# A change to a kernel

A Trainium2 kernel in Tile. Each change is traced through the code before it is run; then its result is given, and at the end why.

## The inputs

From the reference program:

~~~python
D_MODEL = 2048
BATCH = 1
SEQ = 256
DEPTH = 1
DEC_BATCH = 8
DEC_SEQ = 8
PAST_LEN = 2048
PAGE_SIZE = 128
D_A = D_MODEL // 2
CHUNK = 128
SGU_GROUPS = 8
SGU_HEAD = D_A // SGU_GROUPS
D_B = D_MODEL // 2
CONV_WIDTH = 31
N_MEM = 256
N_MEM_HEADS = 4
D_C = D_MODEL // 2
MEM_HEAD_DIM = D_C // N_MEM_HEADS
N_BRANCH = 3
D_FF = 4 * D_MODEL
N_IN = 2 * D_A + 2 * D_B + D_C + N_BRANCH * D_MODEL
SPLITS = [D_A, 2 * D_A, 2 * D_A + D_B, 2 * D_A + 2 * D_B, 2 * D_A + 2 * D_B + D_C]
EPS = 1e-6
kernel_name = "gated_parallel_sgu_conformer_memattn_decoder_step"
_first_inputs = setup_inputs
_narrow_inputs = setup_inputs
~~~

The reference program's inputs, by name, type and shape:

~~~text
x_prompt: float32 [1, 256, 2048]
x_sample: float32 [8, 8, 2048]
mem_prompt: float32 [1, 256, 2048]
cache_mem_k: float32 [1, 8, 256, 4, 256]
cache_mem_v: float32 [1, 8, 256, 4, 256]
state_conv: float32 [1, 8, 30, 1024]
attn_norm_g: float32 [1, 2048]
w_in: float32 [1, 2048, 11264]
b_gate: float32 [1, 6144]
sgu_ln_g: float32 [1, 1024]
sgu_ln_b: float32 [1, 1024]
sgu_w: float32 [1, 8, 128, 128]
sgu_b: float32 [1, 8, 128]
w_a_out: float32 [1, 1024, 2048]
conv_w: float32 [1, 31, 1024]
conv_b: float32 [1, 1024]
conv_ln_g: float32 [1, 1024]
conv_ln_b: float32 [1, 1024]
w_b_out: float32 [1, 1024, 2048]
mem_norm_g: float32 [1, 2048]
w_mem_kv: float32 [1, 2048, 2048]
w_c_out: float32 [1, 1024, 2048]
w_o: float32 [1, 2048, 2048]
mlp_norm_g: float32 [1, 2048]
w_up: float32 [1, 2048, 8192]
w_down: float32 [1, 8192, 2048]
final_norm_g: float32 [2048]
~~~

## The kernel

This version passes the check below. Parts that the changes do not touch are left out, as marked.

~~~python
from collections import defaultdict
from contextlib import ExitStack
import concourse.bass as bass
import concourse.tile as tile
from concourse import mybir
from concourse.masks import make_identity
from concourse._compat import with_exitstack
F32 = mybir.dt.float32
F32R = mybir.dt.float32r
AF = mybir.ActivationFunctionType
ALU = mybir.AluOpType
AX = mybir.AxisListType
D = 2048
NP, NS, NT = 256, 64, 320
DEPTH_LOAD = 4
RAW_BUFS = 3
DEPTH_SPLIT = 2
EPS = 1e-6
CONV_PACE = 0.75
WARM = 5
class PacedVector:
    HALF = ("tensor_scalar", "tensor_copy")
    def __init__(self, engine):
        self.engine = engine
        self.spent = 0.0
    def __getattr__(self, name):
        fn = getattr(self.engine, name)
        def call(*args, **kw):
            out = kw["out"] if "out" in kw else args[0]
            n = out.size() // out.partition_size()
            self.spent += 0.08 + n * (0.0006 if name in self.HALF else 0.00105)
            return fn(*args, **kw)
        return call
@with_exitstack
def decoder_step_kernel(
    ctx: ExitStack,
    tc: tile.TileContext,
    x_prompt, x_sample, mem_prompt, cache_k, cache_v, state_conv,
    attn_g, w_in, b_gate, sgu_ln_g, sgu_ln_b, sgu_w, sgu_b, w_a_out,
    conv_w, conv_b, conv_ln_g, conv_ln_b, w_b_out, mem_g, w_kv,
    w_c_out, w_o, mlp_g, w_up, w_down, final_g,
    y_prompt, y_sample, out_k, out_v, out_hist_p, out_hist_s, out_chunk_v,
):
    nc = tc.nc
    V = PacedVector(nc.vector)
    pool = ctx.enter_context(tc.tile_pool(name="sb", bufs=1))
    psum = ctx.enter_context(tc.tile_pool(name="ps", bufs=1, space=bass.MemoryType.PSUM))
    counter = [0]
    def sb(shape, tag, dt=F32, bufs=1, name=None):
        counter[0] += 1
        return pool.tile(shape, dt, tag=tag, name=f"{name or tag}_{counter[0]}", bufs=bufs)
    def ps_main(shape):
        counter[0] += 1
        return psum.tile(shape, F32, tag="main", name=f"acc_{counter[0]}", bufs=6)
    def ps_misc(shape):
        counter[0] += 1
        return psum.tile(shape, F32, tag="misc", name=f"misc_{counter[0]}", bufs=2)
    def tmp():
        return sb([128, NT], "tr", bufs=3)
    def f32(ap):
        return ap.bitcast(F32)
    def split(hi, lo, src):
        nc.scalar.activation(hi, src, AF.Copy)
        V.tensor_tensor(out=lo, in0=src, in1=f32(hi), op=ALU.subtract)
    def split_scaled(hi, lo, src, g):
        nc.scalar.activation(hi, src, AF.Copy, scale=g)
        V.scalar_tensor_tensor(
            out=lo, in0=src, scalar=g, in1=f32(hi), op0=ALU.mult, op1=ALU.subtract
        )
    delayed = []
    clock = [0]
    def after(n, fn):
        delayed.append((clock[0] + n, fn))
    def run_delayed():
        clock[0] += 1
        due = [d for d in delayed if d[0] <= clock[0]]
        for d in due:
            delayed.remove(d)
            d[1]()
    def newton(r, v, t):
        V.tensor_tensor(out=t, in0=r, in1=r, op=ALU.mult)
        V.tensor_tensor(out=t, in0=t, in1=v, op=ALU.mult)
        V.tensor_scalar(t, t, -0.5, 1.5, op0=ALU.mult, op1=ALU.add)
        V.tensor_tensor(out=r, in0=r, in1=t, op=ALU.mult)
    def flush():
        while delayed:
            delayed.pop(0)[1]()
    def rstd_chain(v, r, t, sums, scale, then=None, gap=1, between=()):
        V.tensor_scalar(v, sums, scale, EPS, op0=ALU.mult, op1=ALU.add)
        def root():
            nc.scalar.activation(r, v, AF.Sqrt)
        def invert():
            V.reciprocal(r, r)
        def refine():
            newton(r, v, t())
            if then:
                then()
        for k, fn in enumerate((root, invert, refine)):
            if gap:
                after((k + 1) * gap, fn)
            else:
                fn()
                for other in between[k:k + 1]:
                    other()
    def rstd_row(v, sums, scale):
        r = sb([128, NT], "rstd")
        rstd_chain(v, r, tmp, sums, scale)
        return r
    def rstd_col(sums, scale, n=1, then=None, gap=1, between=()):
        c = sb([128, 3, 4], "rs", bufs=2)
        v, t, r = c[:, 0, :n], c[:, 1, :n], c[:, 2, :n]
        rstd_chain(v, r, lambda: t, sums, scale, then, gap, between)
        return r
    groups = []
    def add_group(src, k0, nk, n0, kind, key):
        groups.append(dict(src=src, k0=k0, nk=nk, n0=n0, kind=kind, key=key))
    win = w_in[0]
    for n in range(2):
        add_group(win, 0, 16, 3072 + 512 * n, "T", ("glu_b", n))
        add_group(win, 0, 16, 2048 + 512 * n, "T", ("glu_a", n))
    for n in range(2):
        add_group(win, 0, 16, 4096 + 512 * n, "T", ("q", n))
    for n in range(4):
        add_group(w_kv[0], 0, 16, 512 * n, "N", ("kv", n))
    for n in range(4):
        add_group(win, 0, 16, 9216 + 512 * n, "T", ("gC", n))
    for n in range(2):
        add_group(win, 0, 16, 512 * n, "T", ("u", n))
    for n in range(2):
        add_group(win, 0, 16, 1024 + 512 * n, "T", ("v", n))
    for n in range(4):
        add_group(w_c_out[0], 0, 8, 512 * n, "T", ("wC", n))
    for n in range(4):
        add_group(win, 0, 16, 5120 + 512 * n, "T", ("gA", n))
        add_group(w_a_out[0], 0, 8, 512 * n, "T", ("wA", n))
    for n in range(4):
        add_group(win, 0, 16, 7168 + 512 * n, "T", ("gB", n))
        add_group(w_b_out[0], 0, 8, 512 * n, "T", ("wB", n))
    for n in range(4):
        add_group(w_o[0], 0, 16, 512 * n, "T", ("wo", n))
    for f in range(4):
        for n in range(4):
            add_group(w_up[0], 0, 16, 2048 * f + 512 * n, "T", ("up", 4 * f + n))
        for n in range(4):
            add_group(w_down[0], 16 * f, 16, 512 * n, "T", ("down", 4 * f + n))
    halves = []
    first = {}
    for g in groups:
        first[g["key"]] = len(halves)
        for h in range(g["nk"] // 2):
            halves.append((g, h))
    NH = len(halves)
# ... lines 153 to 155 left out
    def pieces(j):
        return (slice(0, 1), slice(1, 2)) if j == 0 else (slice(0, 2),)
    def load_to(i):
        while issued[0] <= min(i, NH - 1):
            j = issued[0]
            g, h = halves[j]
            t = sb([128, 2, 512], "wraw", bufs=RAW_BUFS, name="wraw")
            r0 = (g["k0"] + 2 * h) * 128
            src = g["src"][r0:r0 + 256, g["n0"]:g["n0"] + 512].rearrange("(k p) n -> p k n", p=128)
            for ks in pieces(j):
                nc.sync.dma_start(t[:, ks], src[:, ks])
            raws[j] = t
            issued[0] += 1
    def columns(j, k):
        raw, tiles = parts[j][1][:, k], [p[:, k] for p in parts[j][::2]]
        if halves[j][0]["key"][0] == "q":
            raw = raw.rearrange("p (i j) -> p j i", j=2)
            tiles = [p.rearrange("p (j i) -> p j i", j=2) for p in tiles]
        return [raw] + tiles
    def split_part(j, k):
        g, h = halves[j]
        t, hi = columns(j, k)[:2]
        nc.scalar.activation(hi, t, AF.Copy, scale=col("attn_g", 2 * h + k))
    def residue_part(j, k):
        g, h = halves[j]
        t, hi, lo = columns(j, k)
        V.scalar_tensor_tensor(
            out=lo, in0=t, scalar=col("attn_g", 2 * h + k), in1=f32(hi),
            op0=ALU.mult, op1=ALU.subtract,
        )
    def split_alloc(j):
        hi = sb([128, 2, 512], "whi", F32R, bufs=3, name="whi")
        parts[j] = [hi, raws.pop(j)]
    def residue_alloc(j):
        parts[j].append(sb([128, 2, 512], "wlo", F32R, bufs=3, name="wlo"))
    def split_to(i):
        while issued[1] <= min(i, NH - 1):
            j = issued[1]
            issued[1] += 1
            split_alloc(j)
            if halves[j][0]["src"] is win:
                for k in range(2):
                    split_part(j, k)
            else:
                nc.scalar.activation(parts[j][0], parts[j][1], AF.Copy)
    def residue_to(i):
        while issued[2] <= min(i, NH - 1):
            j = issued[2]
            issued[2] += 1
            residue_alloc(j)
            if halves[j][0]["src"] is win:
                for k in range(2):
                    residue_part(j, k)
            else:
                hi, t, lo = parts[j]
                V.tensor_tensor(out=lo, in0=t, in1=f32(hi), op=ALU.subtract)
    side = defaultdict(list)
    def spread(lo, hi, steps):
        slots = [i for i in range(lo, hi) if not ends[i]] or [lo]
        for s, fn in enumerate(steps):
            side[slots[s * len(slots) // len(steps)]].append(fn)
    def later(at, fn):
        side[at].append(fn)
    S = {}
    def prologue():
        rest = sb([104, 128], "tr", bufs=3, name="vrows")
        S["rest"] = rest
        ag = sb([16, 128], "tr", bufs=3, name="agrows")
        nc.sync.dma_start(ag, attn_g[0].rearrange("(r c) -> r c", c=128))
        xn = sb([128, 2, D], "T1", name="xn")
        xs = sb([64, D], "T2", name="xs")
        xp_v = x_prompt[0].rearrange("(t p) d -> p t d", p=128)
        xs_v = x_sample.rearrange("b s d -> (b s) d")
        def x_load(c0, w):
            cs = slice(c0, c0 + w)
            nc.sync.dma_start(xn[:, :, cs], xp_v[:, :, cs])
            nc.sync.dma_start(xs[:, cs], xs_v[:, cs])
        S["x_load"] = x_load
        for j, (c0, w) in enumerate(((0, 256), (256, 256), (512, 512))):
# ... lines 235 to 249 left out
        S["col"] = {"attn_g": 104}
        for name, src, n in (
            ("mlp_g", mlp_g, 16), ("mem_g", mem_g, 16), ("b_gate", b_gate, 48),
            ("conv_b", conv_b, 8), ("conv_ln_g", conv_ln_g, 8), ("conv_ln_b", conv_ln_b, 8),
        ):
            nc.gpsimd.dma_start(rest[r0:r0 + n, :], src[0].rearrange("(r c) -> r c", c=128))
            S["col"][name] = r0
            r0 += n
# ... lines 258 to 274 left out
    def x_in_step(m):
        pt = ps_misc([128, 512])
        for a, p, c0 in S["toks"]:
            nc.tensor.transpose(
                pt[:, c0:c0 + p], a[:, 128 * m:128 * (m + 1)], S["ident"][:p, :p]
            )
        split(S["hh"][:, m], S["hl"][:, m], pt[:, :NT])
    def early_steps():
        ident = S["ident"]
        ss = {}
        def vec_step():
            vp = ps_misc([128, 512])
            nc.tensor.transpose(vp[:, :104], S["rest"], ident[:104, :104])
            nc.scalar.activation(S["vecs"][:, :104], vp[:, :104], AF.Copy)
            mask = sb([128, 4], "rowmask")
            V.tensor_reduce(
                mask, ident.rearrange("p (h b s) -> p b h s", h=4, b=4), axis=AX.XY, op=ALU.add
            )
            S["mask"] = mask
        def sq_step(c, i):
            a, p, c0 = S["toks"][i]
            d = sb([128, 512], "at", bufs=3)
            nc.scalar.activation(
                d[:p], a[:, 512 * c:512 * (c + 1)], AF.Square, accum_out=S["xss"][:p, i, c:c + 1]
            )
        def rstd_step():
            tot = sb([128, 3], "xst3")
            V.tensor_reduce(tot, S["xss"], axis=AX.X, op=ALU.add)
            ss["r"] = rstd_col(tot, 1.0 / D, 3, spread_step)
        def spread_step():
            for i, (a, p, c0) in enumerate(S["toks"]):
                b = ss[i] = sb([128, 128], "at", bufs=3)
                V.tensor_copy(b[:p], ss["r"][:p, i:i + 1].to_broadcast([p, 128]))
        def row_step():
            pr = ps_misc([128, 512])
            for i, (a, p, c0) in enumerate(S["toks"]):
                nc.tensor.matmul(pr[:, c0:c0 + p], ss[i][:p], ident[:p, :p], start=True, stop=True)
            S["rstd1"] = sb([128, NT], "rstd1")
            nc.scalar.activation(S["rstd1"], pr[:, :NT], AF.Copy)
# ... lines 314 to 317 left out
    def col(name, i):
        c = S["col"][name] + i
        return S["vecs"][:, c:c + 1]
    def conv_setup():
# ... lines 322 to 327 left out
        for g in range(2):
            nc.sync.dma_start(
                hist[:, g], state_conv[0, 4 * g:4 * g + 4].rearrange("b t c -> (b t) c")
            )
        nc.sync.dma_start(cwn, conv_w[0])
        nc.sync.dma_start(out_hist_s[0, :, 0:14, :], state_conv[0, :, 8:22, :])
        for t in cx:
            nc.gpsimd.memset(t[:, :, 0:30], 0.0)
        cw = sb([128, 8, 31], "cw")
        S["cw"] = cw
        steps = []
        def cw_step():
            p = ps_misc([128, 8, 64])
            for ct in range(8):
                nc.tensor.transpose(
                    p[:, ct, :31], cwn[:, 128 * ct:128 * (ct + 1)], ident[:31, :31]
                )
            nc.scalar.activation(cw, p[:, :, :31], AF.Copy)
        steps.append(cw_step)
        def hist_step(ct):
            p = ps_misc([128, 2, 256])
            for g in range(2):
                nc.tensor.transpose(
                    p[:, g, :120], hist[:, g, 128 * ct:128 * (ct + 1)], ident[:120, :120]
                )
            dst = cx[ct // 4][:, ct % 4, 286:590].rearrange("p (b w) -> p b w", w=38)
            for g in range(2):
                nc.scalar.activation(
                    dst[:, 4 * g:4 * g + 4, 0:30],
                    p[:, g, :120].rearrange("p (b t) -> p b t", t=30), AF.Copy,
                )
# ... lines 359 to 361 left out
    def cx_of(ct):
        return S["cx"][ct // 4][:, ct % 4]
    def conv_step(ct, w):
# ... lines 365 to 368 left out
        wc = S["cw"][:, ct, w:w + 1]
        for out, src in ((o, c[:, w:w + NP]), (os_, cs[:, :, w:w + 8])):
            if w == 0:
                V.tensor_scalar(out, src, wc, col("conv_b", ct), op0=ALU.mult, op1=ALU.add)
            else:
                V.scalar_tensor_tensor(
                    out=out, in0=src, scalar=wc, in1=out, op0=ALU.mult, op1=ALU.add
                )
    def conv_state_steps():
        ident = S["ident"]
        steps = []
        def prompt(g):
            p = ps_misc([128, 4, 128])
            for i in range(4):
                nc.tensor.transpose(p[:, i], cx_of(4 * g + i)[:, 158:286], ident)
            t = sb([128, 512], "at", bufs=3)
            nc.scalar.activation(t, p.rearrange("p a b -> p (a b)"), AF.Copy)
            nc.gpsimd.dma_start(out_hist_p[0, 0, :, 512 * g:512 * (g + 1)], t[98:128, :])
        def sample(g):
            p = ps_misc([128, 4, 128])
            d = sb([128, 4, 128], "at", bufs=3)
            for i in range(4):
                c = cx_of(4 * g + i)[:, 286:590].rearrange("p (b w) -> p b w", w=38)
# ... lines 392 to 394 left out
            for i in range(4):
                nc.tensor.transpose(p[:, i], d[:, i], ident)
            t = sb([128, 512], "at", bufs=3)
            nc.scalar.activation(t, p.rearrange("p a b -> p (a b)"), AF.Copy)
            for b in range(8):
# ... lines 400 to 406 left out
    def conv_ln_steps():
        dc = S["dc"]
        steps = []
        st = {}
        def sum_step(c0, c1):
            if c0 == 1:
                st["acc"] = sb([128, NT], "lnacc", name="lnacc")
                V.tensor_tensor(out=st["acc"], in0=dc[:, 0], in1=dc[:, 1], op=ALU.add)
                c0 = 2
            for c in range(c0, c1):
                V.tensor_tensor(out=st["acc"], in0=st["acc"], in1=dc[:, c], op=ALU.add)
        steps.append(lambda: sum_step(1, 4))
        steps.append(lambda: sum_step(4, 8))
        def mean_step():
            st["m"] = ps_misc([128, 512])
            nc.tensor.matmul(st["m"][:, :NT], S["ones"], st["acc"], start=True, stop=True)
            for c in range(4):
                V.tensor_tensor(out=dc[:, c], in0=dc[:, c], in1=st["m"][:, :NT], op=ALU.subtract)
        def mean2_step():
            for c in range(4, 8):
                V.tensor_tensor(out=dc[:, c], in0=dc[:, c], in1=st["m"][:, :NT], op=ALU.subtract)
        steps += [mean_step, mean2_step]
        def sq_step(c0, c1):
            for c in range(c0, c1):
                if c == 0:
                    nc.scalar.activation(st["acc"], dc[:, 0], AF.Square)
                else:
                    t = tmp()
                    nc.scalar.activation(t, dc[:, c], AF.Square)
                    V.tensor_tensor(out=st["acc"], in0=st["acc"], in1=t, op=ALU.add)
        for c in range(0, 8, 2):
            steps.append(lambda c=c: sq_step(c, c + 2))
        def var_step():
            v = ps_misc([128, 512])
            nc.tensor.matmul(v[:, :NT], S["ones"], st["acc"], start=True, stop=True)
            st["r"] = rstd_row(st["acc"], v[:, :NT], 1.0)
        steps.append(var_step)
        return steps, st
    def silu_step(c, st):
        if c == 0:
            flush()
        z, sg = S["dc"][:, c], tmp()
        g, b = col("conv_ln_g", c), col("conv_ln_b", c)
        V.tensor_tensor(out=z, in0=z, in1=st["r"], op=ALU.mult)
        after(1, lambda: nc.scalar.activation(sg, z, AF.Sigmoid, bias=b, scale=g))
        def scale():
            V.tensor_scalar(z, z, g, b, op0=ALU.mult, op1=ALU.add)
            V.tensor_tensor(out=z, in0=z, in1=sg, op=ALU.mult)
        after(2, scale)
    def yb_step(c):
        if c == 0:
            S["yb"] = [sb([128, 8, NT], t, F32R, name="yb") for t in ("T4a", "T4b")]
        split(S["yb"][0][:, c], S["yb"][1][:, c], S["dc"][:, c])
# ... lines 460 to 472 left out
        steps = []
        def tr_step(g0):
            p = ps_misc([128, 4, 128])
            for i in range(4):
                nc.tensor.transpose(p[:, i], wn[:, g0 + i], ident)
            nc.scalar.activation(wT[:, g0:g0 + 4], p, AF.Copy)
        steps += [lambda: tr_step(0), lambda: tr_step(4)]
        def bd_step():
            for b in range(8):
                nc.gpsimd.dma_start(
                    bd[64 + 8 * b:72 + 8 * b, :, 8 * b:8 * b + 8], wT[0:8, :, 0:8]
                )
            lngb = sb([128, 2, 1024], "T5", name="lngb")
            nc.gpsimd.dma_start(lngb[:, 0], sgu_ln_g[0].partition_broadcast(128))
            nc.gpsimd.dma_start(lngb[:, 1], sgu_ln_b[0].partition_broadcast(128))
            S["lngb"] = lngb
        steps.append(bd_step)
        return steps
    def vnat_alloc():
        v01 = sb([128, 2, 1024], "T7", name="vnat01")
        v2b = sb([128, 2, 1024], "T4a", name="vnat2")
        S["vnat"] = (v01[:, 0], v01[:, 1], v2b[:, 0])
        S["sgub"] = v2b[:, 1].rearrange("p (g t) -> p g t", g=8)
        nc.gpsimd.dma_start(
            v2b[:, 1], sgu_b[0].rearrange("g t -> (g t)").partition_broadcast(128)
        )
    TOKW = (0, 128, 192)
    def v_tr_step(n, tt, tiles):
        p = ps_misc([128, 4, 128])
        for i in range(4):
            nc.tensor.transpose(p[:, i], tiles[i][:, TOKW[tt]:TOKW[tt] + 128], S["ident"])
        nc.scalar.activation(
            S["vnat"][tt][:, 512 * n:512 * (n + 1)], p.rearrange("p a b -> p (a b)"), AF.Copy
        )
    def v_ln_steps():
        vn = S["vnat"]
        st = {}
        def stats(tt):
            if tt == 0:
                st["mv"] = sb([128, 3, 2], "bnmv")
            bs = sb([128, 2, 6], "bnst", bufs=2)
            for i in range(2):
                V.bn_stats(bs[:, i], vn[tt][:, 512 * i:512 * (i + 1)])
            V.bn_aggr(st["mv"][:, tt], bs)
        def rstd():
            st["r"] = rstd_col(st["mv"][:, :, 1], 1.0, 3)
        def scale(tt, half):
            if tt == 0 and half == 0:
                flush()
            cs = slice(512 * half, 512 * (half + 1))
            v = vn[tt][:, cs]
            V.scalar_tensor_tensor(
# ... lines 525 to 530 left out
            )
            if tt == 2 and half == 1:
                nc.gpsimd.dma_start(
                    out_chunk_v[0].rearrange("b s c -> (b s) c"), vn[2][64:128, :]
# ... lines 535 to 539 left out
    def mix_step(g):
        vn, sgub, u = S["vnat"], S["sgub"], S["u"][:, g]
        p = ps_misc([128, 512])
        cs = slice(128 * g, 128 * (g + 1))
        for c in range(2):
            nc.tensor.matmul(
# ... lines 546 to 551 left out
        def finish():
            V.tensor_tensor(
                out=t[:, 0:NP].rearrange("p (c t) -> p c t", c=2),
                in0=p[:, 0:NP].rearrange("p (c t) -> p c t", c=2),
                in1=sgub[:, g:g + 1, :].to_broadcast([128, 2, 128]), op=ALU.add,
            )
            V.tensor_tensor(
                out=t[:, NP:NT].rearrange("p (b s) -> p b s", b=8),
                in0=p[:, NP:NT].rearrange("p (b s) -> p b s", b=8),
                in1=sgub[:, g:g + 1, 0:8].to_broadcast([128, 8, 8]), op=ALU.add,
            )
            V.tensor_tensor(out=u, in0=u, in1=t, op=ALU.mult)
        after(1, finish)
    def ya_step(g):
        if g == 0:
            flush()
            S["ya"] = sb([128, 2, 8, NT], "T2", F32R, name="ya")
        split(S["ya"][:, 0, g], S["ya"][:, 1, g], S["u"][:, g])
    def mem_load(i):
        if i == 0:
            S["mem"] = [None, None]
            S["mss"] = sb([128, 2, 2], "mss")
        t = sb([128, 2, 1024], ("T7", "T4a")[i], name="mem")
        nc.sync.dma_start(
            t, mem_prompt[0, :, 1024 * i:1024 * (i + 1)].rearrange("(t p) d -> p t d", p=128)
        )
        S["mem"][i] = t
    def mem_sq_step(i, t):
        for c in range(2):
            d = sb([128, 512], "at", bufs=3)
            src = S["mem"][i][:, t, 512 * c:512 * (c + 1)]
            acc = sb([128, 1], "ss", bufs=3)
            nc.scalar.activation(d, src, AF.Square, accum_out=acc)
            tot = S["mss"][:, 0, t:t + 1]
            if i == 0 and c == 0:
                V.tensor_copy(tot, acc)
            else:
                V.tensor_tensor(out=tot, in0=tot, in1=acc, op=ALU.add)
        if i == 1 and t == 1:
            S["mrstd"] = sb([128, 2], "mrstd")
            r = rstd_col(
                S["mss"][:, 0], 1.0 / D, 2, lambda: V.tensor_copy(S["mrstd"], r)
            )
    def mem_tr_step(k):
        if k == 0:
            S["mh"] = sb([128, 16, 256], "T1", F32R, name="mh")
            S["ml"] = sb([128, 16, 256], "T2", F32R, name="ml")
        p = ps_misc([128, 2, 256])
        for t in range(2):
            nc.tensor.transpose(
                p[:, 0, 128 * t:128 * (t + 1)],
                S["mem"][k // 8][:, t, 128 * (k % 8):128 * (k % 8 + 1)], S["ident"],
            )
        split_scaled(S["mh"][:, k], S["ml"][:, k], p[:, 0], col("mem_g", k))
    def kT_step(n, t, kn):
        if n == 0 and t == 0:
            S["kT"] = sb([128, 8, 256], "T7", name="kT")
        p = ps_misc([128, 4, 128])
        heads = kn.rearrange("p (h i j) -> p h j i", h=2, j=2)
        for j in range(4):
            nc.tensor.transpose(p[:, j], heads[:, j // 2, j % 2], S["ident"])
        nc.scalar.activation(S["kT"][:, 4 * n:4 * n + 4, 128 * t:128 * (t + 1)], p, AF.Copy)
    def attn_prompt_steps(h):
        st = {}
        kt = (2 * h, 2 * h + 1)
        def scores():
            if h == 0:
                S["ob"] = sb([128, 2, 8, NT], "T2", F32R, name="ob")
            st["sc"] = ps_misc([128, 2, 256])
            for t in range(2):
                for j in range(2):
                    nc.tensor.matmul(
                        st["sc"][:, t], S["q"][:, kt[j], 128 * t:128 * (t + 1)],
                        S["kT"][:, kt[j]], start=(j == 0), stop=(j == 1),
                    )
            after(1, peak)
            after(2, soft)
            after(3, scale)
        def peak():
            mx = sb([128, 2], "mx", bufs=2)
            V.reduce_max(mx, st["sc"], axis=AX.X)
            st["nb"] = sb([128, 2], "nb", bufs=2)
            V.tensor_scalar(st["nb"], mx, -1.0 / 16, None, op0=ALU.mult)
        def soft():
            st["p"] = sb([128, 2, 256], "at", bufs=3)
            st["sm"] = sb([128, 2], "sm", bufs=2)
            for t in range(2):
                nc.scalar.activation(
                    st["p"][:, t], st["sc"][:, t], AF.Exp, bias=st["nb"][:, t:t + 1],
                    scale=1.0 / 16, accum_out=st["sm"][:, t:t + 1],
                )
        def scale():
            r = sb([128, 2], "rr", bufs=2)
            V.reciprocal(r, st["sm"])
            for t in range(2):
                V.tensor_scalar(st["p"][:, t], st["p"][:, t], r[:, t:t + 1], None, op0=ALU.mult)
        def tr():
            pp = ps_misc([128, 2, 256])
            for mt in range(2):
                for t in range(2):
                    nc.tensor.transpose(
                        pp[:, mt, 128 * t:128 * (t + 1)],
                        st["p"][:, t, 128 * mt:128 * (mt + 1)], S["ident"],
                    )
            st["pT"] = sb([128, 2, 256], "at", bufs=3)
            nc.scalar.activation(st["pT"], pp, AF.Copy)
        def pv():
            o = ps_misc([128, 2, 256])
            for j in range(2):
                for mt in range(2):
                    nc.tensor.matmul(
                        o[:, j], S["vn"][:, mt, 128 * kt[j]:128 * (kt[j] + 1)],
                        st["pT"][:, mt], start=(mt == 0), stop=(mt == 1),
                    )
            split(S["ob"][:, 0, 2 * h:2 * h + 2, 0:NP], S["ob"][:, 1, 2 * h:2 * h + 2, 0:NP], o)
        return [scores, tr, pv]
    cache_seq = []
    for g in range(2):
        cache_seq += [("k", 4 * g + b) for b in range(4)] + [("v", 4 * g + b) for b in range(4)]
    cache_tiles = {}
    cache_next = [0]
    def cache_load():
        j = cache_next[0]
        if j >= len(cache_seq):
            return
        cache_next[0] += 1
        kind, b = cache_seq[j]
        t = sb([128, 2, 1024], ("T7", "T4a")[j % 2], name="cache")
        cache_tiles[(kind, b)] = t
        if kind == "v":
            src = cache_v[0, b].rearrange("m h d -> m (h d)")
            nc.gpsimd.dma_start(t, src.rearrange("(t p) c -> p t c", p=128))
            return
        rows = t.rearrange("p t (m h e) -> p (t m h) e", m=4, h=4)
        src = cache_k[0, b].rearrange("(k m) h (q e) -> q k (m h) e", k=32, q=4)
        for q in range(4):
            nc.sync.dma_start(rows[32 * q:32 * (q + 1)], src[q])
    def attn_sample_steps(g):
        st = {}
        steps = []
        def tr_k(b, i):
            rows = cache_tiles[("k", b)].rearrange(
                "p t (m h i j) -> p h j (t m) i", m=4, h=4, j=2
            )
            if i == 0:
                st["kT"] = sb([128, 8, 256], "T4b", name="kTb")
            for kt in range(4 * i, 4 * i + 4):
                V.transpose(
                    st["kT"][:, kt].rearrange("p (k m) -> p m k", k=32), rows[:, kt // 2, kt % 2]
                )
            if i == 1:
                cache_tiles.pop(("k", b))
                cache_load()
        def scores(b):
            sc = ps_misc([128, 512])
            for j in range(2):
                for h in range(4):
                    nc.tensor.matmul(
                        sc[32 * h:32 * h + 32, 0:256],
                        S["q"][:, 2 * h + j, NP + 32 * g:NP + 32 * g + 32],
                        st["kT"][:, 2 * h + j], start=(j == 0), stop=(j == 1),
                    )
            nb = sb([128, 2], "nb", bufs=2)
            sm = sb([128, 2], "sm", bufs=2)
            p = st["p"] = tmp()
            def peak():
                mx = sb([128, 2], "mx", bufs=2)
                V.reduce_max(mx[:, 0:1], sc[:, 0:256], axis=AX.X)
                V.tensor_scalar(nb[:, 0:1], mx[:, 0:1], -1.0 / 16, None, op0=ALU.mult)
            def soft():
                nc.scalar.activation(
                    p[:, 0:256], sc[:, 0:256], AF.Exp, bias=nb[:, 0:1], scale=1.0 / 16,
                    accum_out=sm[:, 0:1],
                )
            def scale():
                r = sb([128, 2], "rr", bufs=2)
                V.reciprocal(r[:, 0:1], sm[:, 0:1])
                V.tensor_scalar(
                    p[:, 0:256], p[:, 0:256], r[:, 0:1], S["mask"][:, b % 4:b % 4 + 1],
                    op0=ALU.mult, op1=ALU.mult,
                )
            after(1, peak)
            after(2, soft)
            after(3, scale)
        def tr_p(b):
            b4 = b % 4
            pp = ps_misc([128, 2, 256])
            for mt in range(2):
                nc.tensor.transpose(
                    pp[:, 0, 128 * mt:128 * (mt + 1)], st["p"][:, 128 * mt:128 * (mt + 1)], S["ident"]
                )
            if b4 % 2 == 0:
                st[("pT", b4 // 2)] = sb([128, 2, 256], "at", bufs=3)
            nc.scalar.activation(st[("pT", b4 // 2)][:, b4 % 2], pp[:, 0], AF.Copy)
        def pv(b):
            b4 = b % 4
            v = cache_tiles[("v", b)]
            if b4 == 0:
                st["o"] = ps_misc([128, 512])
            for mt in range(2):
                for h in range(4):
                    nc.tensor.matmul(
                        st["o"][32 * h:32 * h + 32, 0:256],
                        st[("pT", b4 // 2)][:, b4 % 2, 128 * mt + 32 * h:128 * mt + 32 * h + 32],
                        v[:, mt, 256 * h:256 * (h + 1)],
                        start=(b4 == 0 and mt == 0), stop=(b4 == 3 and mt == 1),
                    )
            cache_tiles.pop(("v", b))
            cache_load()
            if b4 == 3:
                st["os"] = tmp()
                nc.scalar.activation(st["os"][:, 0:256], st["o"][:, 0:256], AF.Copy)
        def fin():
            pp = ps_misc([128, 2, 256])
            for j in range(2):
                nc.tensor.transpose(
                    pp[:, j, 0:128], st["os"][:, 128 * j:128 * (j + 1)], S["ident"]
                )
            ob = S["ob"]
            for j in range(2):
                src = pp[:, j, 0:128].rearrange("p (h c) -> p h c", h=4)
                hi = ob[:, 0].rearrange("p (h j) t -> p h j t", j=2)[:, :, j, NP + 32 * g:NP + 32 * g + 32]
                lo = ob[:, 1].rearrange("p (h j) t -> p h j t", j=2)[:, :, j, NP + 32 * g:NP + 32 * g + 32]
                split(hi, lo, src)
        def T(b):
            return [lambda i=i: tr_k(b, i) for i in range(2)]
        def P(b):
            return [lambda: tr_p(b)]
        b0 = 4 * g
        steps += T(b0)
        for b in range(b0, b0 + 3):
            n = T(b + 1)
            steps += [lambda b=b: scores(b)] + n[:1] + P(b) + n[1:]
        v = [lambda b=b: pv(b) for b in range(b0, b0 + 4)]
        steps += [lambda: scores(b0 + 3)] + v[:2] + P(b0 + 3) + v[2:]
        return steps, fin
    def res_of(m):
        return S["res"][:, m]
    def x_back_step(m):
        if m == 0:
            S["res"] = sb([128, 16, NT], "T2", name="res")
        V.tensor_tensor(
            out=res_of(m), in0=f32(S["hh"][:, m]), in1=f32(S["hl"][:, m]), op=ALU.add
        )
    def mlp_rstd():
        p = ps_misc([128, 512])
        nc.tensor.matmul(p[:, :NT], S["ones"], S["sqacc"], start=True, stop=True)
        S["rstd2"] = rstd_row(S["sqacc"], p[:, :NT], 0.5)
    def final_load():
        S["fg"] = sb([128, D], "T7", name="fg")
        nc.gpsimd.dma_start(S["fg"], final_g.partition_broadcast(128))
        S["yn"] = [sb([128, D], t, name="yn") for t in ("T3a", "T3b", "T5")]
        S["fss"] = sb([128, 3, 8], "xss")
        V.memset(S["fss"], 0.0)
    def yn_of(tt):
        return S["yn"][tt]
    def final_step(n, tt):
        p = ps_misc([128, 4, 128])
        for i in range(4):
            nc.tensor.transpose(p[:, i], res_of(4 * n + i)[:, TOKW[tt]:TOKW[tt] + 128], S["ident"])
        flat = p.rearrange("p a b -> p (a b)")
        cs = slice(512 * n, 512 * (n + 1))
        d = sb([128, 512], "at", bufs=3)
        nc.scalar.activation(d, flat, AF.Square, accum_out=S["fss"][:, tt, n:n + 1])
        V.tensor_tensor(out=yn_of(tt)[:, cs], in0=flat, in1=S["fg"][:, cs], op=ALU.mult)
    def final_tile(m):
        p = (ps_misc if m % 2 else ps_main)([128, 512])
        for tt in range(3):
            nc.tensor.transpose(
                p[:, 128 * tt:128 * (tt + 1)], res_of(m)[:, TOKW[tt]:TOKW[tt] + 128], S["ident"]
            )
        return p
    def final_sums(m, p):
        for tt in range(3):
            src = p[:, 128 * tt:128 * (tt + 1)]
            acc = S["fss"][:, tt, 3 + m - 12:4 + m - 12]
            d = sb([128, 512], "at", bufs=3)[:, :128]
            nc.scalar.activation(d, src, AF.Square, accum_out=acc)
    def final_gain(m, p, tts=(0, 1, 2)):
        cs = slice(128 * m, 128 * (m + 1))
        for tt in tts:
            V.tensor_tensor(
                out=yn_of(tt)[:, cs], in0=p[:, 128 * tt:128 * (tt + 1)], in1=S["fg"][:, cs],
                op=ALU.mult,
            )
    def final_out(tiles):
# ... lines 838 to 851 left out
        ):
            cs = slice(c0, c0 + w)
            y, rc = yn_of(tt)[:, cs], r[:, tt:tt + 1]
            if k % 3 == 1:
                nc.scalar.activation(y, y, AF.Copy, scale=rc)
            else:
                V.tensor_scalar(y, y, rc, None, op0=ALU.mult)
            k += 1
            if tt < 2:
                nc.sync.dma_start(y_prompt[0, 128 * tt:128 * (tt + 1), cs], y)
            else:
                nc.sync.dma_start(ys[:, cs], y[64:128])
    def operand(key, kk):
        kind = key[0]
# ... lines 866 to 878 left out
    def act(out, in_, fn, **kw):
        nc.scalar.activation(out, in_, fn, **kw)
    def tt(out, in0, in1, op):
        V.tensor_tensor(out=out, in0=in0, in1=in1, op=op)
    def evac(key, mi, acc):
# ... lines 884 to 886 left out
        if kind in ("glu_b", "v", "gA", "gB", "gC"):
            if kind == "gC":
                if m == 0:
                    S["mg"] = sb([128, 16, NT], "T1", name="mg")
                g = S["mg"][:, m]
            else:
                g = gate[mi] = sb([128, NT], "sg", bufs=4)
            def nonlin():
                tt(g, a, S["rstd1"], ALU.mult)
                if kind == "v":
                    act(g, g, AF.Gelu_apprx_tanh)
                elif kind == "glu_b":
                    act(g, g, AF.Sigmoid)
                else:
                    act(g, g, AF.Sigmoid, bias=col("b_gate", 16 * "ABC".index(kind[1]) + m))
            if kind == "glu_b":
# ... lines 903 to 910 left out
            def put():
                c = cx_of(m)
                tt(c[:, 30:286], a[:, :NP], g[:, :NP], ALU.mult)
                tt(
                    c[:, 286:590].rearrange("p (b w) -> p b w", w=38)[:, :, 30:38],
                    a[:, NP:].rearrange("p (b s) -> p b s", s=8),
                    g[:, NP:].rearrange("p (b s) -> p b s", s=8), ALU.mult,
                )
            return [put]
        if kind == "u":
            if m == 0:
                S["u"] = sb([128, 8, NT], "T3a", name="u")
            u = S["u"][:, m]
            def gelu():
                tt(u, a, S["rstd1"], ALU.mult)
                act(u, u, AF.Gelu_apprx_tanh)
            return [gelu]
        if kind == "q":
            if m == 0:
                S["q"] = sb([128, 8, NT], "T5", name="q")
            return [lambda: tt(S["q"][:, m], a, S["rstd1"], ALU.mult)]
        if kind == "wC":
            return [lambda: tt(S["mg"][:, m], a, S["mg"][:, m], ALU.mult)]
        if kind in ("wA", "wB"):
            mg, g = S["mg"][:, m], gate[mi]
            if kind == "wB" and m == 0:
                S["moh"] = [sb([128, 8, NT], t, F32R, name="moh") for t in ("T3a", "T3b")]
                S["mol"] = [sb([128, 8, NT], t, F32R, name="mol") for t in ("T5", "T7")]
            stages = [lambda: tt(g, a, g, ALU.mult)]
            if kind == "wA":
                return stages + [lambda: tt(mg, mg, g, ALU.add)]
            hi, lo = S["moh"][m // 8][:, m % 8], S["mol"][m // 8][:, m % 8]
            def merge():
                tt(mg, mg, g, ALU.add)
                act(hi, mg, AF.Copy)
            return stages + [merge, lambda: tt(lo, mg, f32(hi), ALU.subtract)]
        if kind == "wo":
            if m == 0:
                S["sqacc"] = sb([128, NT], "lnacc", name="sqacc")
            r = res_of(m)
            t = tmp() if m else S["sqacc"]
            hi, lo = S["hh"][:, m], S["hl"][:, m]
            g = col("mlp_g", m)
            def add():
                tt(r, r, a, ALU.add)
                act(hi, r, AF.Copy, scale=g)
                act(t, r, AF.Square)
            def lower():
                V.scalar_tensor_tensor(
                    out=lo, in0=r, scalar=g, in1=f32(hi), op0=ALU.mult, op1=ALU.subtract
                )
                if m:
                    tt(S["sqacc"], S["sqacc"], t, ALU.add)
            return [add, lower]
        if kind == "up":
            if m == 0:
                S["ah"] = sb([128, 16, NT], "T1", F32R, name="ah")
                S["al"] = [sb([128, 8, NT], t, F32R, name="al") for t in ("T4a", "T4b")]
            t = tmp()
            hi, lo = S["ah"][:, m % 16], S["al"][m % 16 // 8][:, m % 8]
            def relu2():
                V.scalar_tensor_tensor(
                    out=t, in0=t, scalar=0.0, in1=t, op0=ALU.max, op1=ALU.mult
                )
                act(hi, t, AF.Copy)
            return [
                lambda: tt(t, a, S["rstd2"], ALU.mult), relu2,
                lambda: tt(lo, t, f32(hi), ALU.subtract),
            ]
        r = res_of(m % 16)
        return [lambda: tt(r, r, a, ALU.add)]
    pending = []
    def advance():
        for item in list(pending):
            item.pop(0)()
            if not item:
                pending.remove(item)
    def evac_kv(n, t, acc):
        r = S["mrstd"][:, t:t + 1]
        cs = slice(512 * (n % 2), 512 * (n % 2 + 1))
        if n < 2:
            dst = sb([128, 512], "at", bufs=3)
            i0 = first[("kv", n)] + 8
            side[i0].append(lambda: kT_step(n, t, dst))
        else:
            if n == 2 and t == 0:
                S["vn"] = sb([128, 2, 1024], "T4a", name="vn")
            dst = S["vn"][:, t, cs]
        nc.scalar.activation(dst, acc, AF.Copy, scale=r)
        out = out_k if n < 2 else out_v
        nc.gpsimd.dma_start(
            out[0, 0, 128 * t:128 * (t + 1)].rearrange("m h d -> m (h d)")[:, cs], dst
        )
    with tc.manual_schedule():
        prologue()
        f = first
        for i in range(1, 6):
            spread(i, i + 1, [lambda m=m: x_in_step(m) for m in (2 * i + 4, 2 * i + 5)])
        squares, stats = early_steps()
        spread(0, 4, squares)
        later(4, stats[0])
        for fn in [lambda: None] * 3 + [stats[1]]:
            later(6, fn)
        later(7, stats[2])
        later(5, lambda: spread(8, 16, conv_setup()))
        taps = [(ct, w) for ct in range(8) for w in range(31)]
        ready = {0: first[("glu_a", 0)] + 9, 4: first[("glu_a", 1)] + 9}
        b0 = first[("glu_a", 1)] + 9
        later(b0, lambda: spread(b0 + 1, b0 + 9, conv_state_steps()))
        q0, kv0, u0, c0 = f[("q", 0)], f[("kv", 0)], f[("u", 0)], f[("gC", 0)]
        v0, w0, a1, g0 = f[("v", 0)], f[("wC", 0)], f[("gA", 0)], f[("gB", 0)]
        later(16, lambda: mem_load(0))
        later(17, lambda: mem_load(1))
        spread(q0 - 10, q0, [lambda i=i, t=t: mem_sq_step(i, t) for i in range(2) for t in range(2)])
        spread(q0, q0 + 16, [lambda k=k: mem_tr_step(k) for k in range(16)])
        def attn_begin():
            hs = [attn_prompt_steps(h) for h in range(4)]
            (s0, t0, v0_), (s1, t1, v1), (s2, t2, v2), (s3, t3, v3) = hs
            steps = [s0, s1, t0, t1, v0_, s2, v1, s3, t2, t3, v2, v3]
            def loads():
                cache_load()
                cache_load()
            nop = lambda: None
            a, fin_a = attn_sample_steps(0)
            b, fin_b = attn_sample_steps(1)
            steps += [loads, nop, nop] + a + b[:2] + [fin_a] + b[2:] + [nop, fin_b]
            spread(c0 + 1, v0 + 7, steps)
        later(c0, attn_begin)
        later(v0 + 7, vnat_alloc)
        later(v0 + 7, lambda: spread(v0 + 8, v0 + 15, sgu_setup()))
        later(w0 + 2, lambda: spread(w0 + 3, w0 + 13, v_ln_steps()))
        spread(w0 + 12, a1 + 6, [lambda g=g: mix_step(g) for g in range(8)])
        spread(a1 + 1, a1 + 9, [lambda g=g: ya_step(g) for g in range(8)])
        ln0 = g0 - 24
        def ln_begin():
            steps, st = conv_ln_steps()
            steps += [lambda: None] * 2 + [lambda c=c: silu_step(c, st) for c in range(8)]
            spread(ln0 + 1, g0, steps)
        later(ln0, ln_begin)
        spread(g0, g0 + 7, [lambda c=c: yb_step(c) for c in range(8)])
        wo0 = f[("wo", 0)]
        spread(wo0, wo0 + 32, [lambda m=m: x_back_step(m) for m in range(16)])
        up0 = f[("up", 0)]
        later(up0 + 3, mlp_rstd)
        later(up0 + 40, final_load)
        for n in range(3):
            d0 = f[("down", 12 + n)] + 8
            spread(d0, d0 + 3, [lambda n=n, tt=tt: final_step(n, tt) for tt in range(3)])
        backlog = 0.0
        def span(i):
            return 3.2 if halves[i][0]["kind"] == "T" else 2.6
        def pace(i, p, n):
            while taps and i >= ready[taps[0][0] // 4 * 4]:
                late = i >= ln0 or (taps[0][0] < 4 and i >= u0 + 6)
                if not late and backlog + V.spent > CONV_PACE * span(i) * (p + 1) / n:
                    break
                conv_step(*taps.pop(0))
        def fill(i, p, n, busy):
            run_delayed()
            k = -(-len(side[i]) // (n - p))
            for _ in range(k):
                side[i].pop(0)()
            if not busy:
                pace(i, p, n)
        accs, last_tiles = {}, {}
        for i, (g, h) in enumerate(halves):
            if i:
                load_to(i + DEPTH_LOAD)
            V.spent = 0.0
            if i:
                split_to(i + DEPTH_SPLIT)
                residue_to(i + DEPTH_SPLIT - 1)
            key = g["key"]
            hi, _, lo = parts.pop(i)
            last = h == g["nk"] // 2 - 1
            if i == 0:
                for mi in range(4):
                    accs[mi] = ps_main([128, 512])
                for k in range(2):
                    for xs_, ws in ((0, hi), (1, hi), (0, lo)):
                        for mi in range(4):
                            nc.tensor.matmul(
                                accs[mi][:, :NT], ws[:, k, 128 * mi:128 * (mi + 1)],
                                operand(key, k)[xs_], start=(k == 0 and xs_ == 0 and ws is hi),
                                stop=False,
                            )
                    x_in_step(2 + 2 * k)
                    x_in_step(3 + 2 * k)
                    split_to(1 + k)
                    residue_to(1 + k)
                    if k == 0:
                        load_to(4)
                        S["x_load"](1536, 512)
            elif g["kind"] == "T":
                for mi in range(4):
                    if h == 0:
                        accs[mi] = ps_main([128, 512])
                    a = accs[mi][:, :NT]
                    c = 2 * (mi % 2) + mi // 2 if key[0] == "q" else mi
                    ms = slice(128 * c, 128 * (c + 1))
                    for k in range(2):
                        kk = 2 * h + k
                        xh, xl = operand(key, kk)
                        nc.tensor.matmul(a, hi[:, k, ms], xh, start=(kk == 0), stop=False)
                        nc.tensor.matmul(a, hi[:, k, ms], xl, start=False, stop=False)
                        nc.tensor.matmul(
                            a, lo[:, k, ms], xh, start=False, stop=(last and k == 1)
                        )
                    if last:
                        stages = evac(key, mi, accs[mi])
                        stages.pop(0)()
                        advance()
                        if stages:
                            pending.append(stages)
                        if i == NH - 1:
                            for m in {1: (12,), 2: (13,), 3: (14, 15)}.get(mi, ()):
                                last_tiles[m] = final_tile(m)
                                final_sums(m, last_tiles[m])
                                if m > 12:
                                    final_gain(m - 1, last_tiles[m - 1])
                    if mi == (3 if last else 1):
                        residue_to(i + DEPTH_SPLIT)
                    if not last:
                        advance()
                    fill(i, mi, 4, last)
            else:
                for t in range(2):
                    if h == 0:
                        accs[t] = ps_main([128, 512])
                    ms = slice(128 * t, 128 * (t + 1))
                    for k in range(2):
                        kk = 2 * h + k
                        mh, ml = S["mh"][:, kk, ms], S["ml"][:, kk, ms]
                        nc.tensor.matmul(accs[t], mh, hi[:, k], start=(kk == 0), stop=False)
                        nc.tensor.matmul(accs[t], mh, lo[:, k], start=False, stop=False)
                        nc.tensor.matmul(
                            accs[t], ml, hi[:, k], start=False, stop=(last and k == 1)
                        )
                    advance()
                    if t == 0:
                        residue_to(i + DEPTH_SPLIT)
                    if last:
                        evac_kv(key[1], t, accs[t])
                    fill(i, t, 2, last)
            while side[i]:
                side[i].pop(0)()
            backlog = max(0.0, backlog + V.spent - span(i))
        final_out(last_tiles)
        left = [i for i in side if side[i]]
        assert not left, left
_INS = ['x_prompt', 'x_sample', 'mem_prompt', 'cache_mem_k', 'cache_mem_v', 'state_conv', 'attn_norm_g',
        'w_in', 'b_gate', 'sgu_ln_g', 'sgu_ln_b', 'sgu_w', 'sgu_b', 'w_a_out', 'conv_w', 'conv_b',
        'conv_ln_g', 'conv_ln_b', 'w_b_out', 'mem_norm_g', 'w_mem_kv', 'w_c_out', 'w_o', 'mlp_norm_g',
        'w_up', 'w_down', 'final_norm_g']
_OUTS = [((1, 256, 2048), 'float32'), ((8, 8, 2048), 'float32'), ((1, 1, 256, 4, 256), 'float32'),
         ((1, 1, 256, 4, 256), 'float32'), ((1, 1, 30, 1024), 'float32'), ((1, 8, 30, 1024), 'float32'),
         ((1, 8, 8, 1024), 'float32')]
def kernel(**inputs):
    import numpy as _np
    import concourse.bacc as _bacc
    import concourse.tile as _tile
    from concourse import mybir as _mybir
    from concourse.bass_utils import run_bass_kernel_spmd as _run
    nc = _bacc.Bacc("TRN2", target_bir_lowering=False, num_devices=1)
    arrays, args = {}, []
    for name in _INS:
        a = _np.ascontiguousarray(inputs[name])
        arrays[f"in_{name}_dram"] = a
        args.append(nc.dram_tensor(f"in_{name}_dram", a.shape, _mybir.dt.from_np(a.dtype), kind="ExternalInput").ap())
    for i, (shape, dtype) in enumerate(_OUTS):
        dt = _mybir.dt.from_np(_np.dtype(dtype))
        args.append(nc.dram_tensor(f"out_{i}_dram", shape, dt, kind="ExternalOutput").ap())
    with _tile.TileContext(nc) as tc:
        decoder_step_kernel(tc, *args)
    r = _run(nc, [arrays], core_ids=[0])
    got = tuple(r.results[0][f"out_{i}_dram"] for i in range(len(_OUTS)))
    return got
~~~

## The check

Each version is built for the chip and then run in the instruction-level simulator with its race detector on. The run must end, and the outputs must be finite and agree with the reference within bounds. A version can fail by a data race, a semaphore race, a deadlock, NaN or inf, wrong values, a read of memory that it has not written, or a refusal by the build. The simulator fills memory that was never written with NaN and refuses most reads of bytes that still belong to an earlier tile. Tile gives a tile its slot at its first write; tiles of one tag take their slots in the order in which the code first writes them, while other ready work may be reordered; a deadlock over slots is found when the kernel is built. The race detector takes semaphore waits and drains, with what follows from them, as order. Queue order serves between TensorE's matmuls and transposes, except in the row-tile case below; on another engine it does not order a compute instruction's write after an earlier compute instruction's read, whatever the distance. It also counts as data races, when nothing orders them, two engines on one PSUM bank and 32-partition quadrant, reads included; two matmuls from different row tiles of one tiling mode into one bank and quadrant; and two Pool instructions in which different Q7 cores both read or both write the same 16 partitions, the cores being counted from each operand's start partition. A wait on an engine's compute instruction covers its earlier compute instructions. Most reads of SBUF or PSUM bytes last written under another tensor's name are refused, padding included.

## Change 1, to the kernel above

~~~diff
--- before.py
+++ after.py
@@ -18,8 +18,9 @@
 EPS = 1e-6
 CONV_PACE = 0.75
 WARM = 5
+QUARTER = (0, 1)
 class PacedVector:
-    HALF = ("tensor_scalar", "tensor_copy")
+    RATE = {"tensor_scalar": 0.0006, "tensor_copy": 0.0006, "transpose": 0.0023}
     def __init__(self, engine):
         self.engine = engine
         self.spent = 0.0
@@ -28,7 +29,7 @@
         def call(*args, **kw):
             out = kw["out"] if "out" in kw else args[0]
             n = out.size() // out.partition_size()
-            self.spent += 0.08 + n * (0.0006 if name in self.HALF else 0.00105)
+            self.spent += 0.08 + n * self.RATE.get(name, 0.00105)
             return fn(*args, **kw)
         return call
 @with_exitstack
@@ -684,8 +685,11 @@
             return
         rows = t.rearrange("p t (m h e) -> p (t m h) e", m=4, h=4)
         src = cache_k[0, b].rearrange("(k m) h (q e) -> q k (m h) e", k=32, q=4)
+        at = max(S["half"] + 1, S.get("quarter", 0))
         for q in range(4):
-            nc.sync.dma_start(rows[32 * q:32 * (q + 1)], src[q])
+            part = slice(32 * q, 32 * (q + 1))
+            later(at + (q + QUARTER[b > 1]) // 2, lambda q=q, p=part: nc.sync.dma_start(rows[p], src[q]))
+        S["quarter"] = at + 2
     def attn_sample_steps(g):
         st = {}
         steps = []
@@ -1033,7 +1037,7 @@
             nop = lambda: None
             a, fin_a = attn_sample_steps(0)
             b, fin_b = attn_sample_steps(1)
-            steps += [loads, nop, nop] + a + b[:2] + [fin_a] + b[2:] + [nop, fin_b]
+            steps += [loads] + [nop] * 6 + a + b[:2] + [fin_a] + b[2:] + [nop, fin_b]
             spread(c0 + 1, v0 + 7, steps)
         later(c0, attn_begin)
         later(v0 + 7, vnat_alloc)
@@ -1077,6 +1081,7 @@
             if i:
                 load_to(i + DEPTH_LOAD)
             V.spent = 0.0
+            S["half"] = i
             if i:
                 split_to(i + DEPTH_SPLIT)
                 residue_to(i + DEPTH_SPLIT - 1)
~~~

### Trace

1. The diff, hunk by hunk.
 - `QUARTER = (0, 1)` is new, and `RATE` replaces `HALF`, giving `transpose` 0.0023. Only `V.spent` changes, so this affects conv tap pacing.
 - `call` uses `self.RATE.get(name, 0.00105)`.
 - `cache_load`, kind "k": the four quarter DMAs into a tag T7/T4a tile of [128, 2, 1024] are no longer issued at once. They are appended to `side[at + ...]`. `S["quarter"]` is added.
 - `attn_begin`: two nops become six.
 - The main loop sets `S["half"] = i`.

2. Rates. `__getattr__` is reached only for names that are not attributes. `RATE` is a class attribute, and `self.RATE` resolves normally. For names other than transpose the values are unchanged. Transposes now count more time, so `pace` may move taps to later halves. `late` still forces them out before the LN at ln0. The taps stay in order, and Tile tracks their dependencies. This closes.

3. New names. `S["half"]` is set at the top of each half, before `fill`. `cache_load` is reached only through side steps, so the key exists. `S.get("quarter", 0)` has a default. The lambda binds `q` and `p` as defaults, while `rows` and `src` are closures of that single call. `rows[p]` is the same slice as before, on the same queue. The operands are legal.

4. Half numbers. A group with nk=16 has 8 halves.
 - glu occupies 0..31, q 32..47, kv 48..79, gC 80..111, u 112..127 and v 128..143. So c0=80 and v0=128.
 - `spread(c0 + 1, v0 + 7, steps)` covers 81..134, without those marked in `ends`. The definition of `ends` lies in left-out lines. The natural reading is the last half of each group: 87, 95, 103, 111, 119 and 127. That leaves 48 slots. Indices 0..5 are 81..86, 6..12 are 88..94, 13..19 are 96..102, 20..26 are 104..110, 27..33 are 112..118, 34..40 are 120..126 and 41..47 are 128..134.

5. Step list. There are 12 prompt steps, then `loads` as s=12 and nops as 13..18. `a` has 2 + 12 + 6 = 20 steps, s=19..38. `b[:2]` is 39 and 40, `fin_a` is 41, `b[2:]` is 42..59, nop is 60 and `fin_b` is 61. The total is 62, and step s sits at index floor(48s/62).

6. First trip. `loads` at s=12 has index 9, half 91.
 - k0 has at=92 and QUARTER[0]=0, so the quarters run in 92, 92, 93, 93. `quarter` becomes 94.
 - k1 runs in 94, 94, 95, 95.
 - The first reader, `tr_k(0, 0)`, is s=19, index 14, half 97. Both tiles are fully written beforehand in code order, and Tile supplies the DMA wait.
 - k0's first write into T7 comes after prompt `scores` h=3, which reads kT (s=7). k1's into T4a comes after pv h=3 (s=11, index 8, half 90), which reads vn. No slot cycle arises.

7. Middle trips. `tr_k(0, 1)`, s=20, index 15, half 98, loads k2. It has at=99 and b>1, so (q+1)//2 gives 0, 1, 1, 2: halves 99, 100, 100, 101. The reader `tr_k(2, 0)`, s=26, index 20, is half 104. That one is in order. k3 is loaded by s=24, index 18, half 101, into 102, 103, 103, 104. Its reader is s=30, index 23, half 107. Also in order.

8. Do all k loads have that much lead? `cache_seq` puts k4 at j=8 and k5 at j=9, after v0..v3.
 - j=2 and j=3 are loaded by tr_k of k0 and k1, j=4 and j=5 by those of k2 and k3, and j=6 and j=7 by `pv(0)` and `pv(1)`. j=8 comes from `pv(2)` (s=37) and j=9 from `pv(3)` (s=38).
 - The tail of `a` is scores(3)=33, pv0=34, pv1=35, tr_p(3)=36, pv2=37, pv3=38. `tr_k(4, 0)` is s=39 and `tr_k(4, 1)` is s=40.
 - The added nops stand before `a` and put nothing between 37 and 39.

9. k4 by hand. s=37 has index floor(28.6)=28, half 113. at = max(114, 104) = 114. Its quarters go to 114, 115, 115 and 116. s=39 has index floor(30.2)=30, half 115, and s=40 has index 30, also 115.
 - `side[115]` already holds both `tr_k` steps, placed by `spread` in half 80. `later` appends q=1 and q=2 behind them, and `side[i].pop(0)()` takes from the front.
 - So `tr_k(4, 0)` is issued when only partitions 0..31 of the k4 tile have been written in code order.
 - `V.transpose(..., rows[:, kt // 2, kt % 2])` reads all 128 partitions. Partitions 32..127 get no write before it, and q=3 is not issued until half 116.

10. Could something save this order?
 - Tile derives its waits from the traced order. A later DMA becomes a write after the read and not its source.
 - If `ends` excluded nothing, 54 slots would put s=37 at index 32, half 113, and s=39 at index 33, half 114. The reader would be earlier still. Two steps are less than two halves apart in either case, while q=3 needs three halves after the load (half + 1 + 2). The left-out definition does not rescue it.

11. What the bytes hold. The k4 tile is j=8, tag T7. It takes its slot at the q=0 write, once v2 (j=6, same slot) is released after `pv(2)`. Partitions 32..127 were last written under v2's tile, so the read touches bytes of another tile's data. The simulator refuses such a read before any value can reach an output.

12. k5, in brief. It is loaded by s=38, index 29, half 114. at = max(115, 116) = 116, so the quarters run in 116, 117, 117, 118. `tr_k(5, 0)` is s=43, index 33, half 118, ahead of the appended q=3. Partitions 96..127 are unwritten there too. k6 has at=118, so 118..120, and its reader s=47, index 36, is half 122. In order.

13. Deadlock? k4's q=3 DMA in half 116 comes after k4's reads and before k6's first write in half 118. The T7 order therefore stays k4 then k6, and the release of k4 waits only on earlier code. No cycle is visible. Every side entry falls at a future half well below NH, so the final `assert not left` holds.

14. Weighing. The early k loads have enough lead. For k4 the transposes are traced before three of the four quarter loads, and for k5 before the last one. This is fixed by code order and holds on every schedule. The forecast is a refused read of bytes that the cache tile never wrote, met first at `tr_k(4, 0)`.

Verdict before the run: it reads memory that it has not written, or goes out of bounds (chance of passing: 4 in 100).

### Result

The version read memory that it had not written, or went out of bounds.

~~~text
RuntimeError: Attempt to read data for sbuf tensor cache_616_4511 (id: 495) accessed memory that's potentially conflicting with
  - cache_600_4367 (line 52, id: 484)
~~~

## Trying a fix

Steps 9 and 11 found it: `cache_616_4511` (id 495) is likely k4's tile, read over bytes of v2's, likely `cache_600_4367` (id 484). Step 12's k5 has the same slip. Readers must follow the last quarter: empty steps between `a` and `b[:2]` supply that.

~~~diff
--- before.py
+++ after.py
@@ -1038,5 +1038,5 @@
             a, fin_a = attn_sample_steps(0)
             b, fin_b = attn_sample_steps(1)
-            steps += [loads] + [nop] * 6 + a + b[:2] + [fin_a] + b[2:] + [nop, fin_b]
+            steps += [loads] + [nop] * 6 + a + [nop] * 4 + b[:2] + [fin_a] + b[2:] + [nop, fin_b]
             spread(c0 + 1, v0 + 7, steps)
         later(c0, attn_begin)
~~~

With 66 steps over the likely 48 slots, `pv(2)` falls in half 110, k4's quarters in 111 to 113 and `tr_k(4, 0)` in 116; k5's end in 115, its reader is in 120. The other k tiles keep their lead, the tightest being k2, 100 against 101. Denser steps could bring `tr_p` before its delayed `scale`, but two steps still span a half. `fin_b` stays in 134, before `vnat_alloc`. Hidden slot or pacing trouble remains a small risk. Chance of passing: 88 in 100.

The patched version passed the check.

The run passed, so k4's and k5's reads no longer meet unwritten bytes; the half numbers rest on the left-out `ends`, and the patched version was not run on a chip. The patch cures the order by the four empty steps between `a` and `b[:2]`; 66 steps share the range that 62 had, with `b` starting later. All of the change stays. Issuing all four quarters at once for k4 and k5 in `cache_load` should also do by the code (not run), at the cost of that spreading.

## Why change 1 failed

The check refuses bytes that still belong to an earlier tile, and Tile takes its waits from the traced order: a load traced after its reader becomes a write that waits for the read. In the passing kernel `cache_load` issued all four DMAs at once, before any reader. By the code a chip would be harmed too: no DMA into partitions 32 to 127 of k4's tile precedes the read, so the scores would use stale bytes (not run).

The trace in hindsight. The forecast was right, and steps 9 and 11 decided it. One remark in step 10 is false: two steps are not "less than two halves apart in either case", since with 48 slots steps 37 and 39 fall in halves 113 and 115, exactly two apart. Its conclusion stands, because q=3 needs three. The 48 slots rest on the left-out `ends`; step 10 tested the alternative of 54 and found the reader in 114, still too early.

The result settles the refusal in step 11, though the pairing with v2 is only likely. Step 12's second fault, k5, is real by the count, but no run showed it alone; the patched version removes it together with k4's. No deadlock was reported, as step 13 expected.

To carry over. When a load is split into pieces deferred to later steps, count for every caller, not only the first, that each piece is issued before the first reader of its bytes. Include the order inside one half's list, where appended pieces run after entries already queued.
